# Rotary embedding kernel: Tile pools and the critical section replaced by fixed-address tensors and per-engine order edges

A Trainium2 kernel in Tile, reviewed for correctness before it was run.

## The reference

~~~python
import numpy as np
def setup_inputs():
    batch = 8
    seq_len = 2048
    n_heads = 8
    d_head = 64
    return {
        "x": np.random.randn(batch, seq_len, n_heads, d_head).astype(np.float32),
        "cos": np.random.randn(seq_len, d_head // 2).astype(np.float32),
        "sin": np.random.randn(seq_len, d_head // 2).astype(np.float32),
    }
def reference(x: np.ndarray, cos: np.ndarray, sin: np.ndarray) -> np.ndarray:
    x1 = x[..., : x.shape[-1] // 2]
    x2 = x[..., x.shape[-1] // 2 :]
    cos = cos[None, :, None, :]
    sin = sin[None, :, None, :]
    out1 = x1 * cos - x2 * sin
    out2 = x1 * sin + x2 * cos
    return np.concatenate([out1, out2], axis=-1)
import numpy as _np_drawn
_drawn = setup_inputs
def setup_inputs():
    _np_drawn.random.seed(90595198)
    return _drawn()
~~~

## The kernel before

This version passed the check below.

~~~python
import dataclasses
from contextlib import ExitStack
import concourse.bass as bass
import concourse.tile as tile
from concourse import bass_utils, mybir
from concourse._compat import with_exitstack
@with_exitstack
def kernel_body(
    ctx: ExitStack,
    tc: tile.TileContext,
    x: bass.AP,
    cos: bass.AP,
    sin: bass.AP,
    out: bass.AP,
):
    nc = tc.nc
    keep = tc.keep_in_program_order
    f32 = mybir.dt.float32
    PSUM = bass.MemoryType.PSUM
    B, S, H, D = x.shape
    Dh = D // 2
    P = 128
    HD = H * D
    R = S // P
    ROW = R * HD
    UNIT = 4 * HD
    NBUF = 5
    C = 512
    last = B - 1
    xv = x.rearrange("b (q r) h d -> b q (r h d)", q=P)
    ov = out.rearrange("b (q r) h d -> b q (r h d)", q=P)
    cos_src = cos.rearrange("(q r) d -> q r d", q=P)
    sin_src = sin.rearrange("(q r) d -> q r d", q=P)
    pool = ctx.enter_context(tc.tile_pool(name="sb", bufs=1))
    psum = ctx.enter_context(tc.tile_pool(name="ps", bufs=1, space=PSUM))
    def sb(name, shape):
        return pool.tile([P] + shape, f32, tag=name, name=name)
    cos_sb = sb("cos_sb", [R, Dh])
    sin_sb = sb("sin_sb", [R, Dh])
    sgn = sb("sgn", [R, 2, Dh])
    eye = sb("eye", [P])
    neye = sb("neye", [P])
    xts = [sb(f"xt{i}", [ROW]) for i in range(NBUF)]
    RING = 18
    t2 = sb("t2", [RING * HD])
    t1 = psum.tile([P, 5 * HD], f32, tag="t1", name="t1")
    cos_ps = psum.tile([P, R, Dh], f32, tag="cp", name="cos_ps")
    sin_ps = psum.tile([P, R, Dh], f32, tag="sp", name="sin_ps")
    o = psum.tile([P, HD], f32, tag="o", name="o")
    class Count:
        def __init__(self, name):
            self.sem = nc.alloc_semaphore(name)
            self.n = 0
            self.known = {}
        def by(self, ins, engine, n=1):
            ins.then_inc(self.sem, n)
            self.n += n
            for count, v in known.get(engine, {}).items():
                self.known[count] = max(v, self.known.get(count, 0))
            told[(self, self.n)] = dict(self.known)
            return self, self.n
    told = {}
    known = {}
    def wait(engine, point):
        engine.wait_ge(point[0].sem, point[1])
        mine = known.setdefault(engine, {})
        for count, v in [point, *told.get(point, {}).items()]:
            mine[count] = max(v, mine.get(count, 0))
    crit = tc.tile_critical(no_gpsimd_drain=True)
    section = crit.__enter__()
    dve, prod, mm, act = (Count(n) for n in ("dve", "prod", "mm", "act"))
    pairs = [Count(f"pair{i}") for i in range(5)]
    landed = {}
    stored = {}
    read = [None] * RING
    def need(engine, *points):
        for count, v in points:
            if v > known.get(engine, {}).get(count, 0):
                wait(engine, (count, v))
    age = [0] * RING
    tiles = 0
    def place(n, late):
        nonlocal tiles
        at = min(range(RING - n + 1), key=lambda i: max(age[i : i + n]))
        tiles += 1
        age[at : at + n] = [tiles + late] * n
        before = {}
        for p in filter(None, read[at : at + n]):
            before[p[0]] = max(p[1], before.get(p[0], 0))
        return at, list(before.items())
    def load(b):
        parts = [(0, 4), (4, 4), (8, 8)] if b == 0 else [(0, R)]
        if b >= NBUF:
            for point in stored[b - NBUF]:
                wait(nc.sync, point)
        for lo, n in parts:
            cols = slice(lo * HD, (lo + n) * HD)
            ins = nc.sync.dma_start(out=xts[b % NBUF][:, cols], in_=xv[b, :, cols])
            point = Count(f"ld{b}_{lo}").by(ins, nc.sync, 16)
            for r in range(lo, lo + n):
                landed[(b, r)] = point
            if b == 0 and lo == 0:
                cos_in = Count("cos_in").by(nc.sync.dma_start(out=cos_sb, in_=cos_src), nc.sync, 16)
        return cos_in if b == 0 else None
    def store(b, lo, n, needs):
        engine = nc.sync if b == last else nc.scalar
        need(engine, *needs)
        cols = slice(lo * HD, (lo + n) * HD)
        ins = engine.dma_start(out=ov[b, :, cols], in_=xts[b % NBUF][:, cols])
        stored.setdefault(b, []).append(Count(f"st{b}_{lo}").by(ins, engine, 16))
    sin_in = Count("sin_in").by(nc.scalar.dma_start(out=sin_sb, in_=sin_src), nc.scalar, 16)
    cos_in = load(0)
    for b in range(1, NBUF):
        load(b)
    need(nc.gpsimd, prod.by(nc.gpsimd.memset(eye, 0.0), nc.gpsimd))
    eye_done = prod.by(
        nc.gpsimd.affine_select(
            out=eye,
            in_=eye,
            compare_op=mybir.AluOpType.not_equal,
            fill=1.0,
            base=0,
            pattern=[[-1, P]],
            channel_multiplier=1,
        ),
        nc.gpsimd,
    )
    wait(nc.scalar, sin_in)
    nsin_done = act.by(nc.scalar.mul(sgn[:, :, 0, :], sin_sb, -1.0), nc.scalar)
    wait(nc.scalar, cos_in)
    wait(nc.scalar, landed[(0, 0)])
    cos_done = act.by(nc.scalar.copy(cos_ps, cos_sb), nc.scalar)
    sgn_done = act.by(nc.scalar.copy(sgn[:, :, 1, :], sin_sb), nc.scalar)
    sin_done = act.by(nc.scalar.copy(sin_ps, sin_sb), nc.scalar)
    wait(nc.scalar, eye_done)
    neye_done = act.by(nc.scalar.mul(neye, eye, -1.0), nc.scalar)
    def repeat(table, n):
        dims = [table.ap[0][:], table.ap[1][:], [0, n]] + [d[:] for d in table.ap[2:]]
        return dataclasses.replace(table, ap=dims)
    def region(b, lo, n):
        return xts[b % NBUF][:, lo * HD : (lo + n) * HD]
    def products(at, n):
        return t2[:, at * HD : (at + n) * HD]
    def sines(b, lo, n, count, late):
        at, before = place(n, late)
        xt = region(b, lo, n)
        need(nc.gpsimd, *before, landed[(b, lo)])
        if (b, lo) == (0, 0):
            xu = xt.rearrange("p (g u d) -> p g u d", u=2, d=Dh)
            tu = products(at, n).rearrange("p (g u d) -> p g u d", u=2, d=Dh)
            for u, tab in ((1, sin_sb), (0, sgn[:, :, 0, :])):
                need(nc.gpsimd, sin_in if u else nsin_done)
                done = count.by(
                    nc.gpsimd.tensor_mul(
                        out=tu[:, :, u, :].rearrange("p (r h) d -> p r h d", h=H),
                        in0=xu[:, :, 1 - u, :].rearrange("p (r h) d -> p r h d", h=H),
                        in1=repeat(tab[:, lo : lo + n, :], H),
                    ),
                    nc.gpsimd,
                )
            need(nc.gpsimd, sin_done)
            return at, done
        x5 = xt.rearrange("p (r h u d) -> p r h u d", r=n, h=H, u=2)
        swapped = dataclasses.replace(
            x5, offset=x5.offset + Dh, ap=[d[:] for d in x5.ap[:3]] + [[-Dh, 2], x5.ap[4][:]]
        )
        out = products(at, n).rearrange("p (r h u d) -> p r h u d", r=n, h=H, u=2)
        ins = nc.gpsimd.tensor_mul(out=out, in0=swapped, in1=repeat(sgn[:, lo : lo + n], H))
        return at, count.by(ins, nc.gpsimd)
    def times(out, table, b, lo, n):
        return nc.vector.tensor_mul(
            out=out.rearrange("p (r k d) -> p r k d", r=n, d=Dh),
            in0=region(b, lo, n).rearrange("p (r k d) -> p r k d", r=n, d=Dh),
            in1=repeat(table[:, lo : lo + n, :], 2 * H),
        )
    t1_read = cos_done
    copied = neye_done
    turn = 0
    def on_vector(b, lo, n):
        nonlocal t1_read, turn
        pair = pairs[turn]
        turn = (turn + 1) % len(pairs)
        at, done = sines(b, lo, n, pair, 0)
        need(nc.vector, t1_read, landed[(b, lo)])
        wait(nc.vector, pair.by(times(t1[:, : n * HD], cos_ps, b, lo, n), nc.vector))
        t1_read = dve.by(
            nc.vector.tensor_add(out=region(b, lo, n), in0=t1[:, : n * HD], in1=products(at, n)),
            nc.vector,
        )
        read[at : at + n] = [t1_read] * n
        return t1_read
    def on_tensor(b, lo, n, crossed=False):
        nonlocal copied
        if crossed:
            at, before = place(n, n // 2)
            need(nc.vector, landed[(b, lo)], *before, sin_done)
            need(nc.vector, dve.by(times(products(at, n), sin_ps, b, lo, n), nc.vector))
        else:
            at, made = sines(b, lo, n, prod, n // 2)
            need(nc.vector, made)
        wait(nc.tensor, dve.by(times(region(b, lo, n), cos_ps, b, lo, n), nc.vector))
        xt, prods = region(b, lo, n), products(at, n)
        if crossed:
            xu, tu = (a.rearrange("p (g u d) -> p g u d", u=2, d=Dh) for a in (xt, prods))
            groups = [slice(j * 2 * H, (j + 1) * 2 * H) for j in range(n // 2)]
            work = [(xu[:, g, u], tu[:, g, 1 - u], eye if u else neye) for g in groups for u in range(2)]
        else:
            cols = [slice(j * HD, (j + 1) * HD) for j in range(n)]
            work = [(xt[:, c], prods[:, c], eye) for c in cols]
        for xj, tj, sign in work:
            wait(nc.tensor, copied)
            nc.tensor.matmul(o, eye, xj, start=True, stop=False)
            summed = mm.by(nc.tensor.matmul(o, sign, tj, start=False, stop=True), nc.tensor)
            wait(nc.scalar, summed)
            src = o.rearrange("p (g d) -> p g d", d=Dh) if crossed else o
            copied = act.by(nc.scalar.copy(xj, src), nc.scalar)
            read[at : at + n] = [summed] * n
        return copied
    PLANS = (
        "A4 A4 A4 A4",
        "C6 A5 A5",
        "B1 A5 A5 A5",
        "C6 A5 A5",
        "B1 A5 A5 A5",
        "B2 A5 A5 A4",
        "B1 A5 A5 A5",
        "B2 A5 A5 A4",
    )
    FIRST = [(0, 4), (4, 4), (8, 8)]
    LAST = [(0, 7), (7, 5), (12, 3), (15, 1)]
    wait(nc.tensor, eye_done)
    for b in range(B):
        plan, lo = [], 0
        for tile_ in PLANS[b].split():
            plan.append((tile_[0], lo, int(tile_[1])))
            lo += int(tile_[1])
        shares = {0: FIRST, last: LAST}.get(b, [(0, R)])
        done = {}
        for kind, lo, n in plan:
            point = on_vector(b, lo, n) if kind == "A" else on_tensor(b, lo, n, kind == "C")
            for r in range(lo, lo + n):
                done[r] = point
            while shares and all(r in done for r in range(shares[0][0], sum(shares[0]))):
                s0, sn = shares.pop(0)
                needs = {}
                for r in range(s0, s0 + sn):
                    count, v = done[r]
                    needs[count] = max(v, needs.get(count, 0))
                store(b, s0, sn, needs.items())
        if b + NBUF <= last:
            load(b + NBUF)
    for b in range(last + 1 - NBUF, last - 1):
        for point in stored[b]:
            wait(nc.sync, point)
    for engine in (nc.scalar, nc.gpsimd):
        engine.addr_align(128, offset=124)
    crit.__exit__(None, None, None)
    def behind(ins):
        info = mybir.DependencyInfo(mybir.DependencyClass.NoSync, mybir.DependencyReason.DATA)
        tc.add_manual_dep(keep(ins).ins, section.name, info, reason="behind the section")
    late = stored[last][-2][0].sem
    for engine in (nc.vector, nc.scalar, nc.gpsimd):
        behind(engine.wait_ge(late, engine.to_reg(16)))
        behind(engine.sem_inc(nc.alloc_semaphore(f"done_{engine.engine.name}"), 1))
    full = nc.sync.to_reg(16)
    for count, _ in stored[last - 1] + stored[last][::-1]:
        behind(nc.sync.wait_ge(count.sem, full))
    behind(nc.sync.sem_inc(nc.alloc_semaphore("done"), 1))
_INS = ['x', 'cos', 'sin']
_OUTS = [((8, 2048, 8, 64), 'float32')]
def kernel(**inputs):
    import numpy as _np
    import concourse.bacc as _bacc
    import concourse.tile as _tile
    from concourse import mybir as _mybir
    from concourse.bass_utils import run_bass_kernel_spmd as _run
    nc = _bacc.Bacc("TRN2", target_bir_lowering=False, num_devices=1)
    arrays, args = {}, []
    for name in _INS:
        a = _np.ascontiguousarray(inputs[name])
        if a.dtype.kind in "iu":
            a = a.astype(_np.int64)
        arrays[f"in_{name}_dram"] = a
        args.append(nc.dram_tensor(f"in_{name}_dram", a.shape, _mybir.dt.from_np(a.dtype), kind="ExternalInput").ap())
    for i, (shape, dtype) in enumerate(_OUTS):
        dt = _mybir.dt.from_np(_np.dtype(dtype))
        args.append(nc.dram_tensor(f"out_{i}_dram", shape, dt, kind="ExternalOutput").ap())
    with _tile.TileContext(nc) as tc:
        kernel_body(tc, *args)
    r = _run(nc, [arrays], core_ids=[0])
    got = tuple(r.results[0][f"out_{i}_dram"] for i in range(len(_OUTS)))
    return got[0]
~~~

## The change

The kernel already orders all its work with its own semaphores, so this version drops the Tile pools and the critical section around the body. SBUF buffers are laid out by hand from `nc.sbuf_base`, and PSUM buffers are allocated as plain tensors. Each traced instruction is then exempted from Tile's dependencies and semaphores and chained to the previous instruction of its engine, so every stream runs as written. The separate end sequence becomes one run of store waits on the sync engine.

~~~diff
--- before.py
+++ after.py
@@ -15,9 +15,8 @@
 ):
     nc = tc.nc
     keep = tc.keep_in_program_order
     f32 = mybir.dt.float32
-    PSUM = bass.MemoryType.PSUM
     B, S, H, D = x.shape
     Dh = D // 2
     P = 128
     HD = H * D
@@ -30,24 +29,31 @@
     xv = x.rearrange("b (q r) h d -> b q (r h d)", q=P)
     ov = out.rearrange("b (q r) h d -> b q (r h d)", q=P)
     cos_src = cos.rearrange("(q r) d -> q r d", q=P)
     sin_src = sin.rearrange("(q r) d -> q r d", q=P)
-    pool = ctx.enter_context(tc.tile_pool(name="sb", bufs=1))
-    psum = ctx.enter_context(tc.tile_pool(name="ps", bufs=1, space=PSUM))
+    at = -(-nc.sbuf_base // 32) * 32
     def sb(name, shape):
-        return pool.tile([P] + shape, f32, tag=name, name=name)
+        nonlocal at
+        size = 4
+        for n in shape:
+            size *= n
+        ap = nc.alloc_sbuf_tensor_at(name, [P] + shape, f32, offset=at).ap()
+        at += size
+        return ap
+    def ps(name, shape):
+        return nc.alloc_psum_tensor(name, [P] + shape, f32).ap()
     cos_sb = sb("cos_sb", [R, Dh])
     sin_sb = sb("sin_sb", [R, Dh])
     sgn = sb("sgn", [R, 2, Dh])
     eye = sb("eye", [P])
     neye = sb("neye", [P])
     xts = [sb(f"xt{i}", [ROW]) for i in range(NBUF)]
     RING = 18
     t2 = sb("t2", [RING * HD])
-    t1 = psum.tile([P, 5 * HD], f32, tag="t1", name="t1")
-    cos_ps = psum.tile([P, R, Dh], f32, tag="cp", name="cos_ps")
-    sin_ps = psum.tile([P, R, Dh], f32, tag="sp", name="sin_ps")
-    o = psum.tile([P, HD], f32, tag="o", name="o")
+    t1 = ps("t1", [5 * HD])
+    cos_ps = ps("cos_ps", [R, Dh])
+    sin_ps = ps("sin_ps", [R, Dh])
+    o = ps("o", [HD])
     class Count:
         def __init__(self, name):
             self.sem = nc.alloc_semaphore(name)
             self.n = 0
@@ -65,10 +71,10 @@
         engine.wait_ge(point[0].sem, point[1])
         mine = known.setdefault(engine, {})
         for count, v in [point, *told.get(point, {}).items()]:
             mine[count] = max(v, mine.get(count, 0))
-    crit = tc.tile_critical(no_gpsimd_drain=True)
-    section = crit.__enter__()
+    block = nc.cur_bb.bb
+    first = len(block.instructions)
     dve, prod, mm, act = (Count(n) for n in ("dve", "prod", "mm", "act"))
     pairs = [Count(f"pair{i}") for i in range(5)]
     landed = {}
     stored = {}
@@ -248,25 +254,20 @@
                     needs[count] = max(v, needs.get(count, 0))
                 store(b, s0, sn, needs.items())
         if b + NBUF <= last:
             load(b + NBUF)
-    for b in range(last + 1 - NBUF, last - 1):
-        for point in stored[b]:
-            wait(nc.sync, point)
-    for engine in (nc.scalar, nc.gpsimd):
-        engine.addr_align(128, offset=124)
-    crit.__exit__(None, None, None)
-    def behind(ins):
-        info = mybir.DependencyInfo(mybir.DependencyClass.NoSync, mybir.DependencyReason.DATA)
-        tc.add_manual_dep(keep(ins).ins, section.name, info, reason="behind the section")
-    late = stored[last][-2][0].sem
-    for engine in (nc.vector, nc.scalar, nc.gpsimd):
-        behind(engine.wait_ge(late, engine.to_reg(16)))
-        behind(engine.sem_inc(nc.alloc_semaphore(f"done_{engine.engine.name}"), 1))
-    full = nc.sync.to_reg(16)
-    for count, _ in stored[last - 1] + stored[last][::-1]:
-        behind(nc.sync.wait_ge(count.sem, full))
-    behind(nc.sync.sem_inc(nc.alloc_semaphore("done"), 1))
+    for point in [point for b in range(last + 1 - NBUF, B) for point in stored[b]][::-1]:
+        wait(nc.sync, point)
+    nc.sync.sem_inc(nc.alloc_semaphore("done"), 1)
+    before = {}
+    for ins in list(block.instructions)[first:]:
+        tc.no_tile_sem_insts.add(ins.name)
+        tc.declare_no_dep(ins, group="all", keep=[], reason="the kernel's semaphores order them")
+        tc.add_to_no_dep_group("all", ins)
+        if ins.engine in before:
+            info = mybir.DependencyInfo(mybir.DependencyClass.NoSync, mybir.DependencyReason.DATA)
+            tc.add_manual_dep(ins, before[ins.engine], info, reason="in the order written")
+        before[ins.engine] = ins.name
 _INS = ['x', 'cos', 'sin']
 _OUTS = [((8, 2048, 8, 64), 'float32')]
 def kernel(**inputs):
     import numpy as _np
~~~

## The check

The check is the build for the chip, then a run in the instruction-level simulator with its race detector on. The run must end, and the outputs must be finite and agree with the reference within bounds. The ways it can end:

A. it passes
B. a data race: two accesses to the same memory (SBUF, PSUM or DRAM) that nothing orders, a PSUM bank conflict among them
C. a semaphore race: a wait that different increments can meet, or an increment or clear that is not ordered with a wait and can change what the wait sees
D. deadlock or hang: instructions wait on each other for ever, whether the build finds the cycle, the simulator stops, or the run times out
E. NaN or inf turns up in an output or on the way
F. wrong values: finite, but they differ from the reference by more than the check allows
G. a read of memory that was never written or still holds another tile's data, or an access out of bounds
H. the build refuses the kernel: no space, an operand or instruction that the hardware rules do not allow, or a check of the builder such as low-precision accumulation
I. the chip stops the program with an error

## The review, before the run

**Order within each engine (highest risk).** The critical section used to fix program order. Now the loop over `list(block.instructions)[first:]` does it. `first` is taken before the first `Count` and the first DMA, and the loop runs after the last `sem_inc`, so every wait, DMA and compute instruction is covered.

`tc.add_manual_dep(ins, before[ins.engine], info, ...)` passes the later instruction and the earlier one's name. The removed `behind` used the same argument order with `section.name`. The edges form one chain per engine and cannot make a cycle. The code has no runtime control flow, so one block should hold everything.

The order matters because `need` skips waits using `known` and `told`, which assume program order per engine. The chain preserves that.

**Tile's dependencies.** `declare_no_dep(..., group="all", keep=[])` and `add_to_no_dep_group` together remove data edges between members. `no_tile_sem_insts` keeps Tile from adding its own increments. The remaining edges are NoSync and stay on one engine, so no Tile wait should depend on a missing tick.

**SBUF.** Bytes per partition are:
- cos 2048, sin 2048, sgn 4096
- eye 512, neye 512
- five `xt` of 32768, which is 163840
- `t2` 18·512·4 = 36864

The sum is 209920 against about 212992 usable, so 3072 bytes remain for the base. Each size is a multiple of 32 and `at` advances by the full size, so nothing overlaps. No pool remains to claim the same bytes. The `at` inside `place`, `sines`, `on_vector` and `on_tensor` is local to each, so it cannot disturb the allocator's `nonlocal at`.

**PSUM.** `t1` takes five banks, and `cos_ps`, `sin_ps` and `o` take one each. That is exactly eight, each a whole number of 2 KiB banks. No two tensors share a bank.

**Bank and buffer ordering, unchanged.**
- `o`: PE waits `copied` before each start matmul, and ScalarE waits `summed` before its copy.
- `t1`: it is written and read on VectorE, with the `pair` wait between. `need(nc.vector, t1_read, ...)` guards reuse.
- `t2`: `place` returns the old readers, and the next writer waits on them.
- `xts`: `load(b)` for b = 5, 6, 7 waits on every store of b−5 before refilling.

**Semaphore counts.** Each load and store has its own semaphore, raised once by 16 and waited at 16. Each `pair` gets one GpSimd and one VectorE increment per turn, and VectorE waits for the even total. `dve`, `prod`, `mm` and `act` each have one incrementing engine. None of this changed.

**End of kernel.** The stores of batches 0 to 2 (3+1+1) are waited on before reloads. The new final loop covers batches 3 to 7, which is 4+4 = 8 waits. All 13 stores are therefore observed by sync. VectorE, ScalarE and GpSimd lose their trailing waits on `late`, but those protected no buffer; Tile's closing drain and barrier still follow. Dropping `addr_align` affects instruction placement only.

**Deadlock.** The reload of batch 7 is traced after batch 2, before the last batch's stores on sync. It waits for the batch 2 store on ScalarE, which needs only loads already issued. No cycle appears.

**Shapes and numerics.** The `.ap()` results support the slices, `rearrange` and `dataclasses.replace` that tile slices did. Plans still sum to 16 rows, `LAST` covers 7+5+3+1 = 16, and the arithmetic is untouched. All tables and buffers are written before they are read.

**Least trust.** The final loop deserves it. It relies on immediate `wait_ge` and `then_inc` being accepted outside a critical section without `keep_in_program_order`, and on exemptions declared after tracing still taking effect. The old tail already used waits and increments outside the section, which supports acceptance. A build refusal is the main remaining doubt.

Chances: A 75%, B 4%, C 4%, D 4%, E 1%, F 1%, G 2%, H 8%, I 1%.

Forecast: A.

## The result

The version passed the check. It also gave the right result on a Trainium2 chip.

## Why

The change mainly alters two things: where buffers live, and what keeps each engine's stream in written order. The kernel's waits and counts are the same, apart from the tail. Both the earlier version and this one passed the check.

**Order of each stream.** `need` leaves out a wait when `known` says the engine has already seen a count. That relies on the engine running its instructions as traced. The closing loop chains every instruction from `first` on with `tc.add_manual_dep(ins, before[ins.engine], info, ...)`.

The removed `behind` passed the later instruction first and the earlier name second, and the new call does the same. `first` is read before the first DMA and the loop comes after the last `sem_inc`, so the chain covers the whole kernel.

An example of what hangs on it is a B tile. VectorE does `need(nc.vector, made)` and then the in-place multiply by cosine. For these two operands TensorE waits only on that multiply's `dve` count; its other wait, on `copied`, is for `o`. If the multiply moved ahead of the wait, GpSimd could still be reading `x`, and TensorE could read `t2` too early. A chain that missed these instructions could allow this (not run).

**The `pair` semaphores.** These have two incrementing engines, so counts need care. The first tile goes through the `(b, lo) == (0, 0)` branch and makes two GpSimd increments plus one from VectorE. `pairs[0]` therefore stands at 3, then 5, then 7; the other four go 2, 4, 6. VectorE always waits for the full total so far.

GpSimd must not reach a pair's next use before VectorE's wait for the current one is met. Five consecutive A tiles hold at least 21 rows and `RING` is 18, so two of them share a ring row. The later one waits, through `before`, for the earlier one's reader or for the reader of a later user of that row. With three pairs, the fourth A tile would reuse `pairs[0]`; the first four A tiles take 16 rows and share none, so an early GpSimd increment could meet the first tile's wait (not run).

**PSUM.** `t1` takes five banks and `cos_ps`, `sin_ps` and `o` one each, which is all eight. `o` is the bank that two engines share throughout. TensorE does `wait(nc.tensor, copied)` before each group, and ScalarE does `wait(nc.scalar, summed)` before each copy. `copied` starts as `neye_done`, so `neye` is also ready.

**SBUF.** The hand layout adds 209920 bytes per partition above `nc.sbuf_base`, in sizes that are multiples of 32. The build accepted it. A size computed without the factor of 4 would have made tensors overlap (not run).

**The tail.** There are 13 stores. Five are waited on before reloads by `load(5)` to `load(7)`. The last loop waits on the other eight: four from batches 3 to 6 and four from batch 7. Each has its own semaphore, so reversing the list changes nothing in what must be met.

**Not settled.** No run leaves out the chain, `declare_no_dep` or `no_tile_sem_insts`, so the evidence does not show which of them is needed. Extra orderings kept by Tile could also have passed. The value of `nc.sbuf_base` and the effect of dropping `addr_align` are not shown.

## On a chip

A simulator pass can leave open orderings that real timing exposes. The Trainium skill's "VectorE: DVE Perf Modes" reports that a VectorE instruction with no wait in between can read stale data from the one just before it; the code has such a wait between writing `t1` and adding it, `wait(nc.vector, pair.by(...))`. The chip result was right, but how many runs it covers is not shown.

## The review in hindsight

The forecast was right. The deciding step was tying the skipped waits in `need` to program order, and then showing that the new loop spans the whole trace with the same argument order as the removed `behind`: "The chain preserves that." The bank sum, the byte sum and the count of 13 stores also hold.

One step was wrong without harm: "Each `pair` gets one GpSimd and one VectorE increment per turn, and VectorE waits for the even total." The branch `if (b, lo) == (0, 0):` calls `count.by` twice, so `pairs[0]` gets three increments on its first turn and odd totals afterwards.

The same line also stopped short. For a semaphore that two engines raise again on later turns, as here, waiting for the total so far is not enough; it must be shown that GpSimd cannot start the pair's next turn early. `RING = 18` against at least 21 rows in five A tiles shows it, and the review did not work that out.

## What to carry to other kernels

When a scheduling wrapper is replaced by explicit order edges, find what silently relied on program order, such as waits that are skipped because an earlier one covers them. Then check that the edges span every instruction of each engine in the right direction. For a semaphore raised by two engines, count the increments in special-case branches, and show, from the buffer ring or another wait, that the engine which does not wait on it cannot begin the next use before the pending wait is met. With hand-placed buffers, add up bytes and banks in full.
